# A change to a kernel

A Trainium2 kernel in raw Bass. Each change is traced through the code before it is run; then its result is given, and at the end why.

## The inputs

From the reference program:

~~~python
D_MODEL = 1024
BATCH = 1
SEQ = 1024
DEPTH = 1
DEC_BATCH = 1
DEC_SEQ = 32
PAST_LEN = 1024
CHUNK = 64
D_MIX = D_MODEL
D_RET = D_MIX // 2
H_RET = 4
DK_RET = D_RET // H_RET
DV_RET = DK_RET
D_CONV = D_MIX - D_RET
CONV_W = 3
D_IN = 4 * D_RET + 3 * D_CONV
ROPE_THETA = 10000.0
RMS_EPS = 1e-6
PEER_HEADS = 8
N_KEYS = 128
N_EXPERTS = N_KEYS * N_KEYS
PEER_TOPK = 16
D_KEY = 256
D_KEY_HALF = D_KEY // 2
PEER_BLOCK = 256
kernel_name = "hybrid_retention_shortconv_peer_stream_step"
_drawn_inputs = setup_inputs
def setup_inputs(seed: int = 0) -> dict:
    key = jax.random.key(seed)
    ks = jax.random.split(key, 16)
    nrm = jax.random.normal
    f32 = jnp.float32
    return {
        "x_prompt": nrm(ks[0], (BATCH, SEQ, D_MODEL), f32),
        "x_sample": nrm(ks[1], (DEC_BATCH, DEC_SEQ, D_MODEL), f32),
        "state_ret": nrm(ks[2], (DEPTH, DEC_BATCH, H_RET, DK_RET, DV_RET), f32),
        "state_conv": nrm(ks[3], (DEPTH, DEC_BATCH, CONV_W - 1, D_CONV), f32),
        "norm_mix_g": 1.0 + 0.02 * nrm(ks[4], (DEPTH, D_MODEL), f32),
        "w_in": nrm(ks[5], (DEPTH, D_MODEL, D_IN), f32) * D_MODEL ** -0.5,
        "conv_w": nrm(ks[6], (DEPTH, CONV_W, D_CONV), f32) * CONV_W ** -0.5,
        "w_out": nrm(ks[7], (DEPTH, D_MIX, D_MODEL), f32) * D_MIX ** -0.5,
        "norm_ffn_g": 1.0 + 0.02 * nrm(ks[8], (DEPTH, D_MODEL), f32),
        "peer_wq": nrm(ks[9], (DEPTH, D_MODEL, PEER_HEADS * D_KEY), f32) * D_MODEL ** -0.5,
        "peer_keys1": nrm(ks[10], (DEPTH, PEER_HEADS, N_KEYS, D_KEY_HALF), f32) * D_KEY_HALF ** -0.5,
        "peer_keys2": nrm(ks[11], (DEPTH, PEER_HEADS, N_KEYS, D_KEY_HALF), f32) * D_KEY_HALF ** -0.5,
        "peer_u": nrm(ks[12], (DEPTH, N_EXPERTS, D_MODEL), f32) * D_MODEL ** -0.5,
        "peer_v": nrm(ks[13], (DEPTH, N_EXPERTS, D_MODEL), f32) * PEER_HEADS ** -0.5,
        "norm_final_g": 1.0 + 0.02 * nrm(ks[14], (D_MODEL,), f32),
    }
def setup_inputs(seed=0):
    import zlib
    import numpy as np
    out = dict(_drawn_inputs(seed))
    spreads = {}
    factors = {'norm_ffn_g': 2.89, 'norm_final_g': 2.874}
    for name, (base, spread) in spreads.items():
        noise = np.random.default_rng([zlib.crc32(name.encode()), seed]).standard_normal(out[name].shape)
        drawn = base * np.exp(spread * noise) if base else spread * noise
        out[name] = __import__('jax').numpy.asarray(drawn.astype(out[name].dtype))
    for name, factor in factors.items():
        out[name] = (out[name] * factor).astype(out[name].dtype)
    return out
~~~

## The kernel

This version passes the check below. Parts that the changes do not touch are left out, as marked.

~~~python
from contextlib import ExitStack
import concourse.bass as bass
from concourse import mybir
F32 = mybir.dt.float32
I32 = mybir.dt.int32
U32 = mybir.dt.uint32
ALU = mybir.AluOpType
ACT = mybir.ActivationFunctionType
AX_X = mybir.AxisListType.X
P = 128
D = 1024
KC = D // P
SEQ = 1024
DEC = 32
TOK = SEQ + DEC
TILES = SEQ // P
H = 4
RET = H * P
CH = (D - RET) // P
PH = 8
BLK = 2 * PH
NK = 128
TOPK = 16
STEPS = PH * TOPK
QUADS = P // DEC
SAMPLE_STEPS = STEPS // QUADS
RING = 8
PAIR = 2
SLOTS = STEPS // PAIR
WQ_RES = 8
WBUF = 2
STREAMED = BLK - WQ_RES
TOK_A = P
TOK_C = TOK - TOK_A
UNIT = 256
RET_UNITS = 4 * RET // UNIT
CONV_UNITS = 3 * CH
UNITS = CONV_UNITS + RET_UNITS
EPS = 1e-6
LOWEST = -3.0e38
S_ROPE, S_KDECAY, S_QKT, S_SCORES, S_DECAYED, S_OUT, S_GATED, S_GATEDT = 2, 4, 5, 6, 7, 8, 9, 12
S_WOUT = 13
S_X1, S_XN, S_XNT = 21, 22, 23
S_QUERY = 25
S_TOP = 31
S_PAIRS = 47
S_BEST = 48
S_PICK = 56
# ... lines 49 to 63 left out
        self.before = {what: earlier.before[what] + earlier.per[what] if earlier else 0 for what in self.per}
        self.loads_before = [len(range(b, UNITS, earlier.buffers)) if earlier else 0 for b in range(buffers)]
        assert self.per["uses"] % 2 == 0 and self.conv_uses % 2 == 0
    def count(self, what, n=0):
        return self.before[what] + n
    def end(self, what):
        return self.count(what, self.per[what])
    def taken(self, q):
        who = "act" if self.by_act[q] else "dve"
        return who, sum(x == self.by_act[q] for x in self.by_act[:q + 1])
    def last_use(self, unit):
        return max(q for q, use in enumerate(self.uses) if use[0] == unit)
    def slot(self, q):
        return 1 + q * (SLOTS - 2) // len(self.uses)
GROUP_A = Group(0, [P], 4)
GROUP_C = Group(1, [P] * (TILES - 1) + [DEC], 2, GROUP_A)
def layer_kernel(nc, xT, x, w_ret, w_conv, w_out, wq, keysT, uv, g_mix, g_ffn, g_fin, conv_par,
                 ret_state, cos_sin, decay_p, decay_s, edge_p, edge_s, block_decay, ident, sel, iota,
                 y, out_ret_p, out_ret_s, out_conv_p, out_conv_s):
    proj = nc.dram_tensor("proj_scratch", (TOK, 4 * RET), F32).ap()
    convT = nc.dram_tensor("conv_scratch", (CH * P, TOK), F32).ap()
    with ExitStack() as ctx:
        def sb(name, shape, dt=F32):
            return ctx.enter_context(nc.sbuf_tensor(name, shape, dt))
        def sem(name):
            return ctx.enter_context(nc.semaphore(name))
        ring = sb("ring", [P, RING, 2 * D])
        arena = sb("arena", [P, 7680])
        w_out_sb = sb("w_out_sb", [P, KC, D])
        wq_sb = sb("wq_sb", [P, WQ_RES + WBUF, KC, P])
        keys_sb = sb("keys_sb", [P, BLK, NK])
        x1_next = sb("x1_next", [P, D])
        xn_next = sb("xn_next", [P, D])
        xn_cur = sb("xn_cur", [P, D])
        g_ffn_sb = sb("g_ffn_sb", [P, D])
        g_fin_sb = sb("g_fin_sb", [P, D])
        ident_sb = sb("ident_sb", [P, P])
        sel_sb = sb("sel_sb", [P, DEC])
        iota_sb = sb("iota_sb", [P, TOPK])
        decay_p_sb = sb("decay_p_sb", [P, H, P])
        decay_s_sb = sb("decay_s_sb", [DEC, H, DEC])
        edge_p_sb = sb("edge_p_sb", [P, 2, H])
        edge_s_sb = sb("edge_s_sb", [DEC, 2, H])
        cs_sb = sb("cs_sb", [P, 2, P])
        state = sb("state", [P, H, P])
        diag = sb("diag", [P, 2, PAIR, P])
        top_v = sb("top_v", [P, BLK, TOPK])
        top_i = sb("top_i", [P, BLK, TOPK], U32)
        idx_next = sb("idx_next", [P, STEPS], I32)
        idx_cur = sb("idx_cur", [P, STEPS], I32)
        gate_next = sb("gate_next", [P, PH, TOPK])
        gate_cur = sb("gate_cur", [P, STEPS])
        dots = sb("dots", [P, STEPS])
        weights = sb("weights", [P, STEPS])
        reduced = sb("reduced", [P, 2 * PH])
        stat = sb("stat", [P, 8])
        eps_sb = sb("eps_sb", [P, 1])
        g_mix_sb = sb("g_mix_sb", [P, KC])
        par = sb("par", [P, CH, 5])
        new_tail = sb("new_tail", [P, CH, 2, 2])
        flat = ring[:, :, :].rearrange("p r d -> p (r d)")
        xn_a = flat[:, 0:KC * TOK_A].rearrange("p (k t) -> p k t", k=KC)
        xn_c = flat[:, KC * TOK_A:KC * TOK].rearrange("p (k t) -> p k t", k=KC)
# ... lines 127 to 146 left out
        ret_sq = decayed
        ret_o = arena[:, 5120:5632].rearrange("p (h c) -> p h c", h=H)
        catT = arena[:, 5632:6656].rearrange("p (k c) -> p k c", k=KC)
        xnT = catT
        qT = arena[:, 6656:7680].rearrange("p (g b c) -> p g b c", g=2, b=4)
        pairs = arena[:, 0:2048].rearrange("p (h i j) -> p h i j", h=PH, i=TOPK)
        scores = arena[:, 2048:4096].rearrange("p (b n) -> p b n", b=BLK)
        onehot = arena[:, 2048:4096].rearrange("p (k j) -> p k j", j=TOPK)
        left = arena[:, 5120:5376]
        best_v = arena[:, 5376:5504].rearrange("p (h k) -> p h k", h=PH)
        best_i = arena[:, 5504:5632].bitcast(U32).rearrange("p (h k) -> p h k", h=PH)
        half_i = arena[:, 5632:5888].bitcast(U32).rearrange("p (s k) -> p s k", s=2)
        half_f = arena[:, 5888:6144].rearrange("p (s k) -> p s k", s=2)
        pick_f = arena[:, 6144:6400].rearrange("p (s k) -> p s k", s=2)
        top_f = arena[:, 6400:6656].rearrange("p (b k) -> p b k", b=BLK)
        y_sb = arena[:, 6656:7680]
        expert_sum = ctx.enter_context(nc.psum_tensor("expert_sum", [P, D], F32))
        x1_ps = ctx.enter_context(nc.psum_tensor("x1_ps", [P, D], F32))
        tp = ctx.enter_context(nc.psum_tensor("tp", [P, 2, 512], F32))
        mm = ctx.enter_context(nc.psum_tensor("mm", [P, 2, 512], F32))
        bank = [expert_sum[:, 0:512], expert_sum[:, 512:D]]
        rms_ps = [x1_ps[:, 0:512], x1_ps[:, 512:D], tp[:, 1, 0:DEC]]
        consts_in = sem("consts_in")
        eps_set = sem("eps_set")
        xT_in = sem("xT_in")
        g_mix_in = sem("g_mix_in")
        unit_in = [sem(f"unit_in{i}") for i in range(GROUP_A.buffers)]
        squared = sem("squared")
        summed = sem("summed")
        rooted = sem("rooted")
        normed = sem("normed")
        projected = sem("projected")
# ... lines 179 to 209 left out
        keyed = sem("keyed")
        keyed_copied = sem("keyed_copied")
        exp_in = sem("exp_in")
        exp_done = sem("exp_done")
        chosen = sem("chosen")
        mix_dve = sem("mix_dve")
        state_out = sem("state_out")
        landed = [sem(f"landed{i}") for i in range(RING)]
        slot_free = sem("slot_free")
        idx_copied = sem("idx_copied")
        xn_copied = sem("xn_copied")
        gate_copied = sem("gate_copied")
        dotted = sem("dotted")
        gelu_done = sem("gelu_done")
        weighed = sem("weighed")
        diag_ready = sem("diag_ready")
        sum_started = sem("sum_started")
        sum_squared = sem("sum_squared")
        sum_stat = sem("sum_stat")
        y_ready = sem("y_ready")
        y_out = sem("y_out")
        MIX_OPS = 148
        CHUNKS = [(0, 512), (512, 1024), (1024, TOK)]
        TAKEN = dict(act=act_took, dve=dve_took)
        CONSTS = [
            (g_ffn_sb[:, :], g_ffn), (g_fin_sb[:, :], g_fin),
            (ident_sb[:, :], ident), (sel_sb[:, :], sel), (iota_sb[:, :], iota),
            (decay_p_sb[:, :, :], decay_p), (decay_s_sb[:, :, :], decay_s), (edge_p_sb[:, :, :], edge_p),
            (edge_s_sb[:, :, :], edge_s), (keys_sb[:, :, :], keysT),
            (w_out_sb[:, :, :], w_out),
        ]
        pool_waited, dve_waited = sem("pool_waited"), sem("dve_waited")
        def wait(eng, s, value):
            if not isinstance(value, int) or value > 0:
                eng.wait_ge(s, value)
        def wait_apart(eng, s, value):
            if not isinstance(value, int) or value > 0:
                eng.wait_ge(s, value)
                eng.sem_inc(pool_waited if eng is nc.gpsimd else dve_waited, 1)
        def advance(program, slot):
            while program[1] <= slot:
                program[1] = next(program[0], SLOTS + 1)
        def started(generator):
            return [generator, -1]
        def together(*programs):
            programs = [started(p) for p in programs]
            for slot in range(SLOTS + 1):
                for p in programs:
                    advance(p, slot)
        def bc(ap, axis, n):
            ap = ap.unsqueeze(axis)
            shape = list(ap.shape)
            shape[axis] = n
            return ap.broadcast_to(shape)
        def projection_stored(eng, g):
            for q in stored_out:
                eng.wait_ge(q, 16 * g.end("tiles") // 2)
            eng.wait_ge(conv_out_done, 16 * g.end("blocks"))
        def unit_count(g, u):
            return 16 * (g.loads_before[u % g.buffers] + u // g.buffers + 1)
        block = ctx.enter_context(nc.Block())
        @block.sync
        def _(sp):
# ... lines 273 to 293 left out
            def load_tile(t, n):
                rows = bass.ds(t * P, P) if n == P else bass.ds(SEQ, n)
                yield 0
                wait(sp, chosen, t)
                wait(sp, sum_started, t)
                sp.dma_start(qkvg[0:n, :], proj[rows, :]).then_inc(tile_in, 16)
                sp.dma_start(cs_sb[0:n, :, :], cos_sin[rows, :, :]).then_inc(tile_in, 16)
                sp.dma_start(x1_next[0:n, :], x[rows, :]).then_inc(tile_in, 16)
                sp.dma_start(catT[:, H:, 0:n],
                             convT[:, rows].rearrange("(c p) t -> p c t", p=P)).then_inc(tile_in, 16)
                for i in range(STREAMED):
                    if i < WBUF:
                        wait(sp, query_blk, t * BLK)
                    else:
                        b = WQ_RES + i - WBUF
# ... lines 309 to 311 left out
            def store_tile(t, n):
                yield SLOTS
                sp.wait_ge(y_ready, t + 2)
                rows = bass.ds(t * P, P) if n == P else bass.ds(SEQ, n)
                sp.dma_start(y[rows, :], y_sb[0:n, :]).then_inc(y_out, 16)
            def first_tile():
                yield 0
                for dst, src in CONSTS:
                    sp.dma_start(dst, src).then_inc(consts_in, 16)
                projection_stored(sp, GROUP_A)
                sp.wait_ge(projected, GROUP_A.end("uses"))
                yield from load_tile(0, P)
# ... lines 324 to 332 left out
            with sp.Fori(0, TILES - 1) as t:
                together(load_tile(t + 1, P), store_tile(t, P))
            sp.wait_ge(chosen, TILES)
            sp.dma_start(out_ret_p, state[:, :, :]).then_inc(state_out, 16)
            sp.wait_ge(state_out, 16)
            sp.dma_start(state[:, :, :], ret_state).then_inc(state_out, 16)
            together(load_tile(TILES, DEC))
            sp.wait_ge(chosen, TILES + 1)
            sp.dma_start(out_ret_s, state[:, :, :]).then_inc(state_out, 16)
            together(store_tile(TILES - 1, P))
# ... lines 343 to 347 left out
        def _(pool):
            def gathers(base, ks):
                for k in ks:
                    wait_apart(pool, slot_free, base + k + 1)
                    pool.indirect_dma_start(ring[:, k % RING, :], None, uv,
                                            bass.IndirectOffsetOnAxis(ap=idx_cur[:, k:k + 1], axis=0)
                                            ).then_inc(landed[k % RING], 16)
            def take(t, i):
                half = slice(i * STEPS // 2, (i + 1) * STEPS // 2)
                pool.tensor_copy(idx_cur[:, half], idx_next[:, half]).then_inc(idx_copied, 1)
                wait_apart(pool, idx_copied, 2 * t + i + 1)
            with pool.Fori(0, TILES) as t:
                wait_apart(pool, chosen, t + 1)
                take(t, 0)
                gathers(t * STEPS, range(0, 2 * RING))
                take(t, 1)
                gathers(t * STEPS, range(2 * RING, STEPS))
            pool.wait_ge(idx_copied, 2 * TILES + QUADS)
            gathers(TILES * STEPS, range(SAMPLE_STEPS))
        @block.scalar
        def _(act):
            for k in range(KC):
                act.wait_ge(xT_in, 16 * 2 * KC)
                if k >= 2:
                    act.wait_ge(summed, k - 1)
                act.activation(squares[:, k % 2, 0:TOK_A], xn_a[:, k, :], ACT.Square).then_inc(squared, 1)
                act.activation(squares[:, k % 2, TOK_A:], xn_c[:, k, :], ACT.Square).then_inc(squared, 1)
            act.wait_ge(summed, KC)
            act.wait_ge(inits, 1)
            for (lo, hi), src in zip(CHUNKS, rms_ps):
                act.activation(rstd_all[:, lo:hi], src, ACT.Sqrt, bias=eps_sb[:, :], scale=1.0 / D).then_inc(rooted, 1)
            def projection(g):
                for q, (u, kind, i) in enumerate(g.uses):
                    if not g.by_act[q]:
                        continue
                    yield g.slot(q)
                    act.wait_ge(projected, g.count("uses", q + 1))
                    if kind == "C":
                        lo, hi = g.chunks[i]
                        if i == 0:
                            earlier = [p for p in range(q) if g.uses[p][1] == "h"]
                            wait(act, dve_took, g.count("dve", g.taken(earlier[-1])[1] if earlier else 0))
                        act.activation(gate_c[:, lo:hi], bank[q % 2][:, 0:hi - lo], ACT.Copy).then_inc(act_took, 1)
                        continue
                    m = g.tiles[i]
                    wait(act, stored_out[q % 2], 16 * ((g.count("tiles") + q - g.conv_uses) // 2))
                    act.activation(stored[0:m, q % 2, :], bank[q % 2][0:m, 0:UNIT], ACT.Copy).then_inc(act_took, 1)
                    act.wait_ge(act_took, g.count("act", g.taken(q)[1]))
                    row, col = (g.t0 + i) * P, (u - CONV_UNITS) * UNIT
                    act.dma_start(proj[row:row + m, col:col + UNIT], stored[0:m, q % 2, :]).then_inc(stored_out[q % 2], 16)
            def store_conv(g):
                for c in range(CH):
                    last = g.last_use(3 * c + 2)
                    yield g.slot(last + 2)
                    act.wait_ge(dve_took, g.count("dve", g.taken(last)[1]))
                    act.wait_ge(conv_ops, g.count("ops", (c + 1) * g.block_ops))
                    act.dma_start(convT[c * P:(c + 1) * P, g.t0 * P:g.t0 * P + g.tok],
                                  conv_out[:, 0:g.tok]).then_inc(conv_out_done, 16)
            together(projection(GROUP_A), store_conv(GROUP_A))
            def mixer(t, n):
                yield S_ROPE
                act.wait_ge(tile_in, 64 * (t + 1))
                act.activation(qkvg[0:n, 3 * RET:], qkvg[0:n, 3 * RET:], ACT.Silu).then_inc(silu_done, 1)
                yield S_QKT
                for i in range(2):
                    act.wait_ge(qkT_ready, t * 2 + i + 1)
                    act.activation(qkT[:, i * H:(i + 1) * H, 0:n],
                                   tp[:, i, :].rearrange("p (h c) -> p h c", h=H)[:, :, 0:n],
                                   ACT.Copy).then_inc(qkT_copied, 1)
                yield S_GATED + 1
                act.wait_ge(ret_squared, t + 1)
                act.activation(stat[0:n, 0:H], stat[0:n, 0:H], ACT.Sqrt, bias=eps_sb[0:n, :],
                               scale=1.0 / P).then_inc(ret_rooted, 1)
                yield S_GATEDT
                act.wait_ge(gatedT_ready, t + 1)
                act.activation(catT[:, 0:H, 0:n], mm[:, 0, :].rearrange("p (h c) -> p h c", h=H)[:, :, 0:n],
                               ACT.Copy).then_inc(gatedT_copied, 1)
                yield S_X1
                act.wait_ge(x1_ready, t + 1)
                wait(act, xn_copied, t)
                act.activation(xn_next[0:n, :], x1_next[0:n, :], ACT.Square,
                               accum_out=stat[0:n, 4:5]).then_inc(x1_squared, 1)
                act.wait_ge(x1_squared, 2 * t + 1)
                act.activation(stat[0:n, 4:5], stat[0:n, 4:5], ACT.Sqrt, bias=eps_sb[0:n, :],
                               scale=1.0 / D).then_inc(x1_squared, 1)
                yield S_XNT
                for i in range(2):
                    if i:
                        yield S_XNT + 1
                    act.wait_ge(xnT_ready, t * 2 + i + 1)
                    act.activation(xnT[:, i * 4:(i + 1) * 4, 0:n],
                                   tp[:, i, :].rearrange("p (h c) -> p h c", h=4)[:, :, 0:n],
                                   ACT.Copy).then_inc(xnT_copied, 1)
                for g in range(4):
                    yield S_QUERY + 4 * g + 3
                    act.wait_ge(query_blk, t * BLK + 4 * g + 4)
                    if g >= 2:
                        act.wait_ge(keyed, t * 4 + g - 1)
                    if g == 0:
                        wait(act, y_out, 16 * t)
                    act.activation(qT[:, g % 2, :, 0:n],
                                   mm[:, g % 2, :].rearrange("p (b c) -> p b c", b=4)[:, :, 0:n],
                                   ACT.Copy).then_inc(query_copied, 1)
                    yield S_QUERY + 4 * g + 5
                    act.wait_ge(keyed, t * 4 + g + 1)
                    act.activation(scores[0:n, 4 * g:4 * g + 4, :],
                                   tp[0:n, g % 2, :].rearrange("p (b c) -> p b c", b=4),
                                   ACT.Copy).then_inc(keyed_copied, 1)
                yield S_PICK + 1
                act.wait_ge(exp_in, t + 1)
                act.activation(gate_next[0:n], gate_next[0:n], ACT.Exp).then_inc(exp_done, 1)
            def experts(t, steps, n, *between):
                between = [started(p) for p in between]
                act.wait_ge(xn_ready, t + 1)
                if n == P:
                    act.activation(xn_cur[:, :], xn_next[:, :], ACT.Copy).then_inc(xn_copied, 1)
                else:
                    for q in range(QUADS):
                        act.activation(xn_cur[q * DEC:(q + 1) * DEC, :], xn_next[0:DEC, :],
                                       ACT.Copy).then_inc(xn_copied, 1)
                for s in range(steps // PAIR):
                    k = s * PAIR
                    act.wait_ge(dotted, t * STEPS + k + PAIR)
                    act.activation(dots[:, k:k + PAIR], dots[:, k:k + PAIR],
                                   ACT.Gelu_apprx_tanh).then_inc(gelu_done, 1)
                    for p in between:
                        advance(p, s)
                act.wait_ge(slot_free, RING + t * STEPS + steps)
                act.wait_ge(y_out, 16 * t + 16)
                act.activation(y_sb[0:n, :], expert_sum[0:n, :], ACT.Square,
                               accum_out=stat[0:n, 6:7]).then_inc(sum_squared, 1)
                act.wait_ge(sum_squared, 2 * t + 1)
                act.activation(stat[0:n, 6:7], stat[0:n, 6:7], ACT.Sqrt, bias=eps_sb[0:n, :],
                               scale=1.0 / D).then_inc(sum_squared, 1)
            together(mixer(0, P), projection(GROUP_C), store_conv(GROUP_C))
            projection_stored(act, GROUP_C)
            with act.Fori(0, TILES - 1) as t:
                experts(t, STEPS, P, mixer(t + 1, P))
            experts(TILES - 1, STEPS, P, mixer(TILES, DEC))
            experts(TILES, SAMPLE_STEPS, DEC)
        @block.tensor
        def _(pe):
            pe.wait_ge(normed, 1)
            for k in range(KC):
                pe.wait_ge(squared, 2 * k + 2)
# ... lines 493 to 496 left out
            def projection(g):
                xn = xn_c if g is GROUP_C else xn_a
                for q, (u, kind, i) in enumerate(g.uses):
                    yield g.slot(q)
                    if q == 0:
                        wait(pe, act_took, g.count("act"))
                        wait(pe, dve_took, g.count("dve"))
                    if q >= 2:
                        who, n = g.taken(q - 2)
                        pe.wait_ge(TAKEN[who], g.count(who, n))
                    if q == 0 or u != g.uses[q - 1][0]:
                        pe.wait_ge(unit_in[u % g.buffers], unit_count(g, u))
                    if kind == "tile":
                        w = units[u % g.buffers].rearrange("p (k n) -> p k n", k=KC)
                        m = g.tiles[i]
                        for k in range(KC):
                            ins = pe.matmul(bank[q % 2][0:m, 0:UNIT], xn[:, k, i * P:i * P + m], w[:, k, :],
                                            start=(k == 0), stop=(k == KC - 1))
                    else:
                        w = units[u % g.buffers][:, 0:KC * P].rearrange("p (k n) -> p k n", k=KC)
                        lo, hi = g.chunks[i]
                        for k in range(KC):
                            ins = pe.matmul(bank[q % 2][:, 0:hi - lo], w[:, k, :], xn[:, k, lo:hi],
                                            start=(k == 0), stop=(k == KC - 1))
                    ins.then_inc(projected, 1)
# ... lines 522 to 524 left out
            def mixer(t, n):
# ... lines 526 to 539 left out
                for h in range(H):
                    v = qkvg[0:n, 2 * RET + h * P:2 * RET + (h + 1) * P]
                    pe.matmul(mm[0:n, 1, h * P:(h + 1) * P], decayed[0:n, h, 0:n], v, start=True, stop=True)
                    pe.matmul(tp[0:n, 0, h * P:(h + 1) * P], qkT[:, h, 0:n], state[:, h, :], start=True, stop=True)
                    ins = pe.matmul(tp[:, 1, h * P:(h + 1) * P], k_dec[0:n, h, :], v, start=True, stop=True)
                ins.then_inc(ret_ready, 1)
                yield S_GATEDT
                pe.wait_ge(gated, t + 1)
                for h in range(H):
                    ins = pe.transpose(mm[:, 0, h * P:h * P + n], ret_o[0:n, h, :], ident_sb[0:n, 0:n])
                ins.then_inc(gatedT_ready, 1)
                for k in range(KC):
                    yield S_WOUT + k
                    if k == 0:
                        pe.wait_ge(gatedT_copied, t + 1)
                    for j in range(2):
                        ins = pe.matmul(x1_ps[0:n, j * 512:(j + 1) * 512], catT[:, k, 0:n],
                                        w_out_sb[:, k, j * 512:(j + 1) * 512], start=(k == 0), stop=(k == KC - 1))
                    ins.then_inc(wout_chunk, 1)
                yield S_XNT
                pe.wait_ge(xn_ready, t + 1)
                for i in range(2):
                    if i:
                        yield S_XNT + 1
                    for j in range(4):
                        k = 4 * i + j
                        ins = pe.transpose(tp[:, i, j * P:j * P + n], xn_next[0:n, k * P:(k + 1) * P],
                                           ident_sb[0:n, 0:n])
                    ins.then_inc(xnT_ready, 1)
                def w_of(b):
                    return wq_sb[:, b if b < WQ_RES else WQ_RES + (b - WQ_RES) % WBUF]
# ... lines 571 to 582 left out
                        break
                    if b == 0:
                        pe.wait_ge(xnT_copied, t * 2 + 2)
                    if j == 0 and g >= 2:
                        pe.wait_ge(query_copied, t * 4 + g - 1)
                    if b >= WQ_RES:
                        i = b - WQ_RES
                        pe.wait_ge(wbuf_in[i % WBUF], t * (16 * STREAMED // WBUF) + (i // WBUF + 1) * 16)
                    for k in range(KC):
                        ins = pe.matmul(mm[:, g % 2, j * P:j * P + n], w_of(b)[:, k, :], xnT[:, k, 0:n],
                                        start=(k == 0), stop=(k == KC - 1))
                    ins.then_inc(query_blk, 1)
            def experts(t, steps, n, *between):
                between = [started(p) for p in between]
                pe.wait_ge(xn_ready, t + 1)
                pe.wait_ge(y_ready, t + 1)
                for j in range(2):
                    ins = pe.matmul(expert_sum[0:n, j * 512:(j + 1) * 512], ident_sb[0:n, 0:n],
                                    x1_next[0:n, j * 512:(j + 1) * 512], start=True, stop=False,
                                    skip_group_check=True)
                ins.then_inc(sum_started, 1)
                for s in range(steps // PAIR):
                    pe.wait_ge(diag_ready, t * SLOTS + s + 1)
                    for i in range(PAIR):
                        k = s * PAIR + i
                        for j in range(2):
                            ins = pe.matmul(expert_sum[0:n, j * 512:(j + 1) * 512], diag[:, s % 2, i, 0:n],
                                            ring[:, k % RING, D + j * 512:D + (j + 1) * 512],
                                            start=False, stop=(k == steps - 1), skip_group_check=True)
                        ins.then_inc(slot_free, 1)
                    for p in between:
                        advance(p, s)
            together(mixer(0, P), projection(GROUP_C))
            pe.wait_ge(act_took, GROUP_C.end("act"))
            pe.wait_ge(dve_took, GROUP_C.end("dve"))
            pe.wait_ge(conv_out_done, 16 * GROUP_C.end("blocks"))
            pe.sem_inc(slot_free, RING)
            with pe.Fori(0, TILES - 1) as t:
                experts(t, STEPS, P, mixer(t + 1, P))
            experts(TILES - 1, STEPS, P, mixer(TILES, DEC))
            experts(TILES, SAMPLE_STEPS, DEC)
        @block.vector
        def _(dve):
            dve.sem_inc(y_ready, 1)
            dve.memset(ones, 1.0).then_inc(normed, 1)
            dve.memset(eps_sb[:, :], EPS).then_inc(inits, 1)
            dve.memset(state[:, :, :], 0.0).then_inc(inits, 1)
# ... lines 630 to 634 left out
            for k in range(KC):
                dve.scalar_tensor_tensor(xn_a[:, k, :], xn_a[:, k, :], g_mix_sb[:, k:k + 1], rstd_all[:, 0:TOK_A],
                                         ALU.mult, ALU.mult).then_inc(normed, 1)
            for k in range(KC):
                dve.scalar_tensor_tensor(xn_c[:, k, :], xn_c[:, k, :], g_mix_sb[:, k:k + 1], rstd_all[:, TOK_A:],
                                         ALU.mult, ALU.mult).then_inc(normed, 1)
            def projection(g):
                length = g.prompt + (2 + DEC if g.sample else 0)
                def pieces(lo, hi):
                    if not g.sample or hi <= g.prompt:
                        return [(lo, hi, 0)]
                    return [(lo, g.prompt, 0), (g.prompt, hi, 2)]
                for j in range(CH):
                    done = j * g.block_ops
                    at = {kind: [q for q, use in enumerate(g.uses) if use[:2] == (3 * j + i, kind)]
                          for i, kind in enumerate("ChB")}
                    yield g.slot(at["h"][0])
                    if j == 0:
                        dve.wait_ge(par_in, 16)
                        wait(dve, conv_ops, g.count("ops"))
                    dve.tensor_copy(taps[:, 0:2], new_tail[:, j, 0, :]).then_inc(conv_ops, 1)
                    done += 1
                    if g.sample:
                        dve.tensor_copy(taps[:, g.prompt + 2:g.prompt + 4], par[:, j, 3:5]).then_inc(conv_ops, 1)
                        done += 1
                    for (lo, hi), q, qc in zip(g.chunks, at["h"], at["C"]):
                        yield g.slot(q)
                        dve.wait_ge(projected, g.count("uses", q + 1))
                        dve.wait_ge(act_took, g.count("act", g.taken(qc)[1]))
                        for a, b, shift in pieces(lo, hi):
                            ins = dve.tensor_tensor(taps[:, 2 + a + shift:2 + b + shift],
                                                    bank[q % 2][:, a - lo:b - lo], gate_c[:, a:b], ALU.mult)
                            if b < hi:
                                ins.then_inc(conv_ops, 1)
                                done += 1
                        ins.then_inc(dve_took, 1)
                    dve.wait_ge(conv_ops, g.count("ops", done))
                    dve.wait_ge(dve_took, g.count("dve", g.taken(at["h"][-1])[1]))
                    for i in range(3):
                        w = par[:, j, i:i + 1]
                        if i == 0:
                            dve.tensor_scalar(conv_y[:, 0:length], taps[:, 0:length], w, None,
                                              ALU.mult).then_inc(conv_ops, 1)
                        else:
                            dve.scalar_tensor_tensor(conv_y[:, 0:length], taps[:, i:i + length], w,
                                                     conv_y[:, 0:length], ALU.mult, ALU.add).then_inc(conv_ops, 1)
                        done += 1
                        dve.wait_ge(conv_ops, g.count("ops", done))
                    dve.tensor_copy(new_tail[:, j, 0, :], taps[:, g.prompt:g.prompt + 2]).then_inc(conv_ops, 1)
                    done += 1
                    if g.sample:
                        dve.tensor_copy(new_tail[:, j, 1, :], taps[:, length:length + 2]).then_inc(conv_ops, 1)
                        done += 1
                    for (lo, hi), q in zip(g.chunks, at["B"]):
                        yield g.slot(q)
                        dve.wait_ge(projected, g.count("uses", q + 1))
                        if lo == 0:
                            wait(dve, conv_out_done, 16 * (g.count("blocks") + j))
                        for a, b, shift in pieces(lo, hi):
                            ins = dve.tensor_tensor(conv_out[:, a:b], bank[q % 2][:, a - lo:b - lo],
                                                    conv_y[:, a + shift:b + shift], ALU.mult)
                            if b < hi:
                                ins.then_inc(conv_ops, 1)
                                done += 1
                        ins.then_inc(dve_took, 1)
                    assert done == (j + 1) * g.block_ops, (done, g.block_ops)
            together(projection(GROUP_A))
            def mixer(t, n):
                done = [0]
                def op(ins):
                    ins.then_inc(mix_dve, 1)
                    done[0] += 1
                def settle(apart=False):
                    (wait_apart if apart else wait)(dve, mix_dve, t * MIX_OPS + done[0])
                edge = edge_p_sb if n == P else edge_s_sb
                decay = decay_p_sb if n == P else decay_s_sb
# ... lines 711 to 721 left out
                settle()
                dve.tensor_tensor(rot[0:n], rot[0:n], swap[0:n], ALU.add).then_inc(rotated, 1)
                yield S_KDECAY
                dve.wait_ge(rotated, t + 1)
# ... lines 726 to 729 left out
                if n == P:
                    dve.tensor_tensor(decayed[:, :, :], mm[:, 0, :].rearrange("p (h c) -> p h c", h=H),
                                      decay[:, :, :], ALU.mult).then_inc(decayed_ready, 1)
                else:
                    dve.wait_ge(state_out, 32)
                    dve.tensor_tensor(decayed[0:n, :, 0:n],
                                      mm[0:n, 0, :].rearrange("p (h c) -> p h c", h=H)[:, :, 0:n],
                                      decay[:, :, :], ALU.mult).then_inc(decayed_ready, 1)
                yield S_GATED
                dve.wait_ge(ret_ready, t + 1)
# ... lines 740 to 751 left out
                settle()
                dve.tensor_reduce(stat[0:n, 0:H], sq, AX_X, ALU.add).then_inc(ret_squared, 1)
                yield S_GATED + 2
                dve.wait_ge(ret_rooted, t + 1)
# ... lines 756 to 760 left out
                dve.tensor_tensor(o, o, qkvg[0:n, 3 * RET:].rearrange("p (h c) -> p h c", h=H),
                                  ALU.mult).then_inc(gated, 1)
                yield S_X1
                dve.wait_ge(wout_chunk, (t + 1) * KC)
                dve.tensor_tensor(x1_next[0:n, :], x1_next[0:n, :], x1_ps[0:n, :], ALU.add).then_inc(x1_ready, 1)
                yield S_XN
                dve.wait_ge(x1_squared, 2 * t + 2)
                op(dve.reciprocal(stat[0:n, 5:6], stat[0:n, 4:5]))
                settle()
                dve.scalar_tensor_tensor(xn_next[0:n, :], x1_next[0:n, :], stat[0:n, 5:6], g_ffn_sb[0:n, :],
                                         ALU.mult, ALU.mult).then_inc(xn_ready, 1)
                for b in range(BLK):
                    yield S_TOP + b
# ... lines 774 to 806 left out
                yield S_PICK
                wait(dve, gate_copied, t)
                dve.tensor_tensor(gate_next[0:n], best_v[0:n], best_v[0:n, :, 0:1].broadcast_to([n, PH, TOPK]),
                                  ALU.subtract).then_inc(exp_in, 1)
# ... lines 811 to 836 left out
                settle()
                wait(dve, idx_copied, 2 * t)
                dve.scalar_tensor_tensor(idx_next[0:n, :], pick_f[0:n, 0, :], float(NK), pick_f[0:n, 1, :],
                                         ALU.mult, ALU.add).then_inc(chosen, 1)
                assert done[0] == MIX_OPS, done[0]
            def experts(t, steps, n, *between):
                between = [started(p) for p in between]
                dve.wait_ge(chosen, t + 1)
                if n == P:
                    dve.tensor_copy(gate_cur[:, :], gate_next[:].rearrange("p h k -> p (h k)")).then_inc(gate_copied, 1)
                else:
                    gates = gate_next[:].rearrange("p h k -> p (h k)")
                    for q in range(QUADS):
                        rows, cols = slice(q * DEC, (q + 1) * DEC), slice(q * steps, (q + 1) * steps)
                        dve.tensor_copy(idx_cur[rows, 0:steps], idx_next[0:DEC, cols]).then_inc(idx_copied, 1)
                        dve.tensor_copy(gate_cur[rows, 0:steps], gates[0:DEC, cols]).then_inc(gate_copied, 1)
                copies = 1 if n == P else QUADS
                dve.wait_ge(gate_copied, t + copies)
                dve.wait_ge(xn_copied, t + copies)
                for s in range(steps // PAIR):
                    for i in range(PAIR):
                        k = s * PAIR + i
                        dve.wait_ge(landed[k % RING], t * 16 * (STEPS // RING) + 16 * (k // RING + 1))
                        u = ring[:, k % RING, 0:D]
                        dve.tensor_tensor_reduce(u, u, xn_cur[:, :], 1.0, 0.0, ALU.mult, ALU.add,
                                                 dots[:, k:k + 1]).then_inc(dotted, 1)
                    k = s * PAIR
                    dve.wait_ge(gelu_done, t * SLOTS + s + 1)
                    dve.tensor_tensor(weights[:, k:k + PAIR], dots[:, k:k + PAIR], gate_cur[:, k:k + PAIR],
                                      ALU.mult).then_inc(weighed, 1)
                    dve.wait_ge(weighed, t * SLOTS + s + 1)
                    eye = ident_sb if n == P else sel_sb
                    dve.wait_ge(slot_free, t * STEPS + (s - 1) * PAIR + RING)
                    dve.tensor_tensor(diag[:, s % 2, :, 0:n], bc(eye[:, 0:n], 1, PAIR),
                                      bc(weights[:, k:k + PAIR], 2, n), ALU.mult).then_inc(diag_ready, 1)
                    for p in between:
                        advance(p, s)
                dve.wait_ge(sum_squared, 2 * t + 2)
                dve.reciprocal(stat[0:n, 7:8], stat[0:n, 6:7]).then_inc(sum_stat, 1)
                dve.wait_ge(sum_stat, t + 1)
                dve.scalar_tensor_tensor(y_sb[0:n, :], expert_sum[0:n, :], stat[0:n, 7:8], g_fin_sb[0:n, :],
                                         ALU.mult, ALU.mult).then_inc(y_ready, 1)
            dve.wait_ge(consts_in, 16 * len(CONSTS))
            together(mixer(0, P), projection(GROUP_C))
            with dve.Fori(0, TILES - 1) as t:
                experts(t, STEPS, P, mixer(t + 1, P))
            experts(TILES - 1, STEPS, P, mixer(TILES, DEC))
            experts(TILES, SAMPLE_STEPS, DEC)
_OUTS = [("y", (TOK, D)), ("ret_p", (P, H, P)), ("ret_s", (P, H, P)), ("conv_p", (P, CH, 2)), ("conv_s", (P, CH, 2))]
def constants():
    import numpy as np
    f = np.float32
    half = P // 2
    inv = np.power(f(10000.0), -np.arange(half, dtype=f) / f(half)).astype(f)
    angle = (np.arange(TOK, dtype=f)[:, None] * inv[None, :]).astype(f)
    cos, sin = np.cos(angle).astype(f), np.sin(angle).astype(f)
    cos_sin = np.stack([np.concatenate([cos, cos], 1), np.concatenate([-sin, sin], 1)], 1)
    lg = np.log1p(-np.exp2(-5.0 - np.arange(H))).astype(f).astype(np.float64)
    scale = P ** -0.5
    def tables(n, chunk):
        i = np.arange(n)
        seen = (i[:, None] // chunk) <= (i[None, :] // chunk)
        decay = np.exp(lg[None, :, None] * np.abs(i[:, None] - i[None, :])[:, None, :]) * seen[:, None, :] * scale
        edge = np.stack([np.exp(lg[None, :] * (i[:, None] + 1.0)) * scale,
                         np.exp(lg[None, :] * (n - 1.0 - i[:, None]))], 1)
        return decay.astype(f), edge.astype(f), [float(v) for v in np.exp(lg * n)]
    dp, ep, cp = tables(P, 64)
    ds, es, cs = tables(DEC, DEC)
    eye = np.eye(P, dtype=f)
    sel = np.tile(np.eye(DEC, dtype=f), (QUADS, 1))
    iota = np.tile(np.arange(TOPK, dtype=f), (P, 1))
    return dict(cos_sin=cos_sin, decay_p=dp, decay_s=ds, edge_p=ep, edge_s=es, ident=eye, sel=sel, iota=iota), (cp, cs)
def kernel(x_prompt, x_sample, state_ret, state_conv, norm_mix_g, w_in, conv_w, w_out, norm_ffn_g, peer_wq,
# ... lines 910 to 921 left out
    def by_channel(v):
        return v.reshape(-1, CH, P).transpose(2, 1, 0)
# ... lines 924 to 939 left out
    for name, v in data.items():
        v = np.ascontiguousarray(v)
        arrays[f"in_{name}"] = v
        aps[name] = nc.dram_tensor(f"in_{name}", v.shape, mybir.dt.from_np(v.dtype), kind="ExternalInput").ap()
    outs = [nc.dram_tensor(f"out_{n}", s, F32, kind="ExternalOutput").ap() for n, s in _OUTS]
# ... lines 945 to 948 left out
    def ret(v):
        return v.transpose(1, 0, 2)[None, None]
    def conv(v):
        return v.transpose(2, 1, 0).reshape(1, 1, 2, CH * P)
# ... lines 953 to 955 left out
~~~

## The check

Each version is built for the chip and then run in the instruction-level simulator with its race detector on. The run must end, and the outputs must be finite and agree with the reference within bounds. A version can fail by a data race, a semaphore race, a deadlock, NaN or inf, wrong values, a read of memory that it has not written, or a refusal by the build. The simulator fills memory that was never written with NaN and refuses most reads of bytes that still belong to an earlier tile.

## Change 1, to the kernel above

~~~diff
--- before.py
+++ after.py
@@ -106,7 +106,6 @@
         edge_s_sb = sb("edge_s_sb", [DEC, 2, H])
         cs_sb = sb("cs_sb", [P, 2, P])
         state = sb("state", [P, H, P])
-        diag = sb("diag", [P, 2, PAIR, P])
         top_v = sb("top_v", [P, BLK, TOPK])
         top_i = sb("top_i", [P, BLK, TOPK], U32)
         idx_next = sb("idx_next", [P, STEPS], I32)
@@ -160,6 +159,7 @@
         pick_f = arena[:, 6144:6400].rearrange("p (s k) -> p s k", s=2)
         top_f = arena[:, 6400:6656].rearrange("p (b k) -> p b k", b=BLK)
         y_sb = arena[:, 6656:7680]
+        sum_T = arena[:, 2048:3072].rearrange("p (k t) -> p k t", k=KC)
         expert_sum = ctx.enter_context(nc.psum_tensor("expert_sum", [P, D], F32))
         x1_ps = ctx.enter_context(nc.psum_tensor("x1_ps", [P, D], F32))
         tp = ctx.enter_context(nc.psum_tensor("tp", [P, 2, 512], F32))
@@ -222,7 +222,10 @@
         dotted = sem("dotted")
         gelu_done = sem("gelu_done")
         weighed = sem("weighed")
-        diag_ready = sem("diag_ready")
+        scaled = sem("scaled")
+        sum_copied = sem("sum_copied")
+        sum_back = sem("sum_back")
+        folded = sem("folded")
         sum_started = sem("sum_started")
         sum_squared = sem("sum_squared")
         sum_stat = sem("sum_stat")
@@ -366,6 +369,7 @@
             gathers(TILES * STEPS, range(SAMPLE_STEPS))
         @block.scalar
         def _(act):
+            act.sem_inc(sum_copied, 1)
             for k in range(KC):
                 act.wait_ge(xT_in, 16 * 2 * KC)
                 if k >= 2:
@@ -465,16 +469,26 @@
                     for q in range(QUADS):
                         act.activation(xn_cur[q * DEC:(q + 1) * DEC, :], xn_next[0:DEC, :],
                                        ACT.Copy).then_inc(xn_copied, 1)
-                for s in range(steps // PAIR):
-                    k = s * PAIR
-                    act.wait_ge(dotted, t * STEPS + k + PAIR)
-                    act.activation(dots[:, k:k + PAIR], dots[:, k:k + PAIR],
-                                   ACT.Gelu_apprx_tanh).then_inc(gelu_done, 1)
-                    for p in between:
-                        advance(p, s)
+                def scale(k):
+                    act.wait_ge(weighed, t * STEPS + k + 1)
+                    v = ring[:, k % RING, D:2 * D]
+                    act.activation(v, v, ACT.Copy, scale=weights[:, k:k + 1]).then_inc(scaled, 1)
+                for k in range(steps):
+                    act.wait_ge(dotted, t * STEPS + k + 1)
+                    act.activation(dots[:, k:k + 1], dots[:, k:k + 1], ACT.Gelu_apprx_tanh).then_inc(gelu_done, 1)
+                    if k:
+                        scale(k - 1)
+                    if k % PAIR == PAIR - 1:
+                        for p in between:
+                            advance(p, k // PAIR)
+                scale(steps - 1)
                 act.wait_ge(slot_free, RING + t * STEPS + steps)
+                act.wait_ge(chosen, t + 2 if n == P else t + 1)
+                summed_T = expert_sum[:, :].rearrange("p (k t) -> p k t", k=KC)
+                act.activation(sum_T[:, :, :], summed_T, ACT.Copy).then_inc(sum_copied, 1)
+                act.wait_ge(sum_back, t + 1)
                 act.wait_ge(y_out, 16 * t + 16)
-                act.activation(y_sb[0:n, :], expert_sum[0:n, :], ACT.Square,
+                act.activation(y_sb[0:n, :], x1_ps[0:n, :], ACT.Square,
                                accum_out=stat[0:n, 6:7]).then_inc(sum_squared, 1)
                 act.wait_ge(sum_squared, 2 * t + 1)
                 act.activation(stat[0:n, 6:7], stat[0:n, 6:7], ACT.Sqrt, bias=eps_sb[0:n, :],
@@ -552,6 +566,7 @@
                     yield S_WOUT + k
                     if k == 0:
                         pe.wait_ge(gatedT_copied, t + 1)
+                        wait(pe, y_ready, t)
                     for j in range(2):
                         ins = pe.matmul(x1_ps[0:n, j * 512:(j + 1) * 512], catT[:, k, 0:n],
                                         w_out_sb[:, k, j * 512:(j + 1) * 512], start=(k == 0), stop=(k == KC - 1))
@@ -595,23 +610,28 @@
             def experts(t, steps, n, *between):
                 between = [started(p) for p in between]
                 pe.wait_ge(xn_ready, t + 1)
-                pe.wait_ge(y_ready, t + 1)
-                for j in range(2):
-                    ins = pe.matmul(expert_sum[0:n, j * 512:(j + 1) * 512], ident_sb[0:n, 0:n],
-                                    x1_next[0:n, j * 512:(j + 1) * 512], start=True, stop=False,
+                pe.wait_ge(sum_copied, t + 1)
+                for c in range(KC):
+                    ins = pe.matmul(expert_sum[:, c * P:c * P + n], x1_next[0:n, c * P:(c + 1) * P],
+                                    ident_sb[0:n, 0:n], is_transpose=True, start=(c % 4 == 0), stop=False,
                                     skip_group_check=True)
                 ins.then_inc(sum_started, 1)
-                for s in range(steps // PAIR):
-                    pe.wait_ge(diag_ready, t * SLOTS + s + 1)
-                    for i in range(PAIR):
-                        k = s * PAIR + i
-                        for j in range(2):
-                            ins = pe.matmul(expert_sum[0:n, j * 512:(j + 1) * 512], diag[:, s % 2, i, 0:n],
-                                            ring[:, k % RING, D + j * 512:D + (j + 1) * 512],
-                                            start=False, stop=(k == steps - 1), skip_group_check=True)
-                        ins.then_inc(slot_free, 1)
-                    for p in between:
-                        advance(p, s)
+                for k in range(steps):
+                    pe.wait_ge(scaled, t * STEPS + k + 1)
+                    for c in range(KC):
+                        ins = pe.matmul(expert_sum[:, c * P:(c + 1) * P], ring[:, k % RING, D + c * P:D + (c + 1) * P],
+                                        ident_sb[:, :], is_transpose=True, start=False, stop=(k == steps - 1),
+                                        skip_group_check=True)
+                    ins.then_inc(slot_free, 1)
+                    if k % PAIR == PAIR - 1:
+                        for p in between:
+                            advance(p, k // PAIR)
+                pe.wait_ge(sum_copied, t + 2)
+                if n < P:
+                    pe.wait_ge(folded, 1)
+                for c in range(KC):
+                    ins = pe.transpose(x1_ps[0:n, c * P:(c + 1) * P], sum_T[:, c, 0:n], ident_sb[:, :])
+                ins.then_inc(sum_back, 1)
             together(mixer(0, P), projection(GROUP_C))
             pe.wait_ge(act_took, GROUP_C.end("act"))
             pe.wait_ge(dve_took, GROUP_C.end("dve"))
@@ -853,28 +873,29 @@
                 copies = 1 if n == P else QUADS
                 dve.wait_ge(gate_copied, t + copies)
                 dve.wait_ge(xn_copied, t + copies)
-                for s in range(steps // PAIR):
-                    for i in range(PAIR):
-                        k = s * PAIR + i
-                        dve.wait_ge(landed[k % RING], t * 16 * (STEPS // RING) + 16 * (k // RING + 1))
-                        u = ring[:, k % RING, 0:D]
-                        dve.tensor_tensor_reduce(u, u, xn_cur[:, :], 1.0, 0.0, ALU.mult, ALU.add,
-                                                 dots[:, k:k + 1]).then_inc(dotted, 1)
-                    k = s * PAIR
-                    dve.wait_ge(gelu_done, t * SLOTS + s + 1)
-                    dve.tensor_tensor(weights[:, k:k + PAIR], dots[:, k:k + PAIR], gate_cur[:, k:k + PAIR],
+                def weigh(k):
+                    dve.wait_ge(gelu_done, t * STEPS + k + 1)
+                    dve.tensor_tensor(weights[:, k:k + 1], dots[:, k:k + 1], gate_cur[:, k:k + 1],
                                       ALU.mult).then_inc(weighed, 1)
-                    dve.wait_ge(weighed, t * SLOTS + s + 1)
-                    eye = ident_sb if n == P else sel_sb
-                    dve.wait_ge(slot_free, t * STEPS + (s - 1) * PAIR + RING)
-                    dve.tensor_tensor(diag[:, s % 2, :, 0:n], bc(eye[:, 0:n], 1, PAIR),
-                                      bc(weights[:, k:k + PAIR], 2, n), ALU.mult).then_inc(diag_ready, 1)
-                    for p in between:
-                        advance(p, s)
+                for k in range(steps):
+                    dve.wait_ge(landed[k % RING], t * 16 * (STEPS // RING) + 16 * (k // RING + 1))
+                    u = ring[:, k % RING, 0:D]
+                    dve.tensor_tensor_reduce(u, u, xn_cur[:, :], 1.0, 0.0, ALU.mult, ALU.add,
+                                             dots[:, k:k + 1]).then_inc(dotted, 1)
+                    if k:
+                        weigh(k - 1)
+                    if k % PAIR == PAIR - 1:
+                        for p in between:
+                            advance(p, k // PAIR)
+                weigh(steps - 1)
+                if n < P:
+                    dve.wait_ge(sum_copied, t + 2)
+                    quads = sum_T[:, :, :].rearrange("p k (q i) -> p k i q", q=QUADS)
+                    dve.tensor_reduce(sum_T[:, :, 0:n], quads, AX_X, ALU.add).then_inc(folded, 1)
                 dve.wait_ge(sum_squared, 2 * t + 2)
                 dve.reciprocal(stat[0:n, 7:8], stat[0:n, 6:7]).then_inc(sum_stat, 1)
                 dve.wait_ge(sum_stat, t + 1)
-                dve.scalar_tensor_tensor(y_sb[0:n, :], expert_sum[0:n, :], stat[0:n, 7:8], g_fin_sb[0:n, :],
+                dve.scalar_tensor_tensor(y_sb[0:n, :], x1_ps[0:n, :], stat[0:n, 7:8], g_fin_sb[0:n, :],
                                          ALU.mult, ALU.mult).then_inc(y_ready, 1)
             dve.wait_ge(consts_in, 16 * len(CONSTS))
             together(mixer(0, P), projection(GROUP_C))
~~~

### Trace

1. Hunks in order.
- `diag` (SBUF, [P, 2, PAIR, P]) is removed.
- `sum_T` is added on arena columns 2048:3072, inside `scores` and `onehot`.
- Semaphore `diag_ready` gives way to `scaled`, `sum_copied`, `sum_back` and `folded`.
- ACT gains `sem_inc(sum_copied, 1)`.
- ACT `experts` goes from one Gelu per pair to one per step. It gains `scale(k)` on `ring[:, k % RING, D:2 * D]`, a copy of `expert_sum` to `sum_T`, and a square that reads `x1_ps`.
- PE `mixer` gains `wait(pe, y_ready, t)` before the output projection.
- PE `experts` transposes into `expert_sum` with `is_transpose=True`, waits on `scaled`, and ends with transposes of `sum_T` into `x1_ps`.
- DVE `experts` weighs each step one step late, folds `sum_T` for the sample tile, and reads `x1_ps` for `y_sb`.

2. Start values. ACT's increment makes `sum_copied` 1, and PE at t = 0 waits for `sum_copied` of t + 1 = 1, so it passes. At t = 1 it waits for 2, which ACT reaches with its copy of tile 0. All increments of `sum_copied` come from ACT. `scaled` starts at 0, and PE at k = 0 waits for 1.

3. Do the accumulation bits suit the new layout? For c = 0 and c = 4 `start` is true, one for each 2 KiB bank (512 fp32, four blocks of 128). The Trainium skill's PSUM page says that a first matmul clears the bits of its whole bank and quadrants, and that a later write without the flag overwrites where the bit is clear. So c = 1, 2, 3 overwrite, as intended. For the sample tile only columns c*128 to c*128+31 receive x1; the remaining columns have clear bits and are overwritten by the first expert. That page denies accumulation to transposes of 1- or 2-byte elements; these are fp32. It does not state outright that an fp32 transpose adds, so that remains a risk of its own.

4. The weight chain. DVE runs dot k, then `weigh(k - 1)`; ACT runs Gelu k, then `scale(k - 1)`. At k = 0: dot 0 gives `dotted` 1 and Gelu 0 gives `gelu_done` 1. At k = 1: dot 1, then `weigh(0)` waits for `gelu_done` 1 and makes `weighed` 1; ACT does Gelu 1, then `scale(0)` waits for `weighed` 1 and makes `scaled` 1. PE step 0 can then run. These steps alone form no cycle.

5. Can a gather overwrite a slot too soon? The pool waits for `slot_free` of base + k + 1, with RING given at the start. PE's increment for step k follows `scaled` k + 1, which follows `weighed` k + 1, which follows the dot. Both halves of the slot are therefore finished with. Closed by `pe.wait_ge(scaled, t * STEPS + k + 1)`.

6. The lag changes where ACT and DVE call the mixer relative to their scales and weighs. ACT calls `advance(p, k // PAIR)` at odd k. At k = 2s + 1 its queue holds Gelu 0 to 2s + 1 and only scales 0 to 2s, so `scaled` can be at most t*STEPS + 2s + 1. PE calls `advance(p, s)` after step k = 2s + 1, whose first line waits for `scaled` of t*STEPS + 2s + 2. That last increment is `scale(2s + 1)`, which ACT issues in its iteration k = 2s + 2, after its own mixer section s. Does any ACT mixer section wait for a PE section in the same slot?

7. Test with s = 12, t = 0. ACT's `yield S_GATEDT` is slot 12, followed by `act.wait_ge(gatedT_ready, t + 1)`. The mixer here is `mixer(t + 1, P)`, so the value is 2. PE's mixer also has `yield S_GATEDT`, followed by its wait on `gated` and `ins.then_inc(gatedT_ready, 1)`. Both are in slot 12, since `advance` runs a section when the yielded number is at most the slot.

8. ACT at k = 25: Gelu 25, `scale(24)`, so `scaled` is 25; then section 12, where it waits for `gatedT_ready` 2. PE at k = 25 waits for `scaled` 26 before its transposes and before `advance(p, 12)`. `scale(25)` comes only at ACT's k = 26, behind the blocked wait. The PSUM page gives ScalarE a strict FIFO queue, and the semaphore wait is in ACT's stream ahead of the scale. So ACT waits for PE and PE for ACT.

9. Could `gatedT_ready` already be 2? `mixer(0, P)` ran before the loop and gave one increment; the second comes from `mixer(1, P)`, whose transposes are the ones in question. Nothing else printed increments it. Could PE have run section 12 earlier? Only `advance(p, 12)` reaches a yield of 12, after step 25. The cycle therefore stands. In the older code ACT's section s came after Gelu of the whole pair, and `diag_ready` came from DVE without further ACT work, so this cycle is new.

10. Other slots with the same shape: `S_XNT` = 23 has ACT waiting for `xnT_ready`, incremented by PE in the same slot. `S_QKT` may block sooner, but PE's section there is in lines left out. A wait one slot back is harmless: PE's section s - 1 needs `scale(2s - 1)`, issued at ACT's k = 2s.

11. The tail of `experts`. `sum_T` lies under `scores`, and ACT waits for `chosen` of t + 2 before writing it, which is after DVE's last mixer operation on `onehot`. The reuse of `x1_ps` by the next output projection is held by `wait(pe, y_ready, t)`. Neither place is reached at t = 0 if step 8 holds.

12. Operands: the scale `weights[:, k:k + 1]` is a [P, 1] per-partition operand, which the ScalarE page allows; whether the builder takes it with `ACT.Copy` is not stated. The identity operand and the [128, 128] outputs fit in one bank each. DVE's fold reads and writes overlapping parts of `sum_T`, a value risk for the sample tile only, long after the stop.

13. Weighing: the ACT and PE cycle of steps 6 to 9 depends on no timing and occurs in the first loop trip, by step 25 at the latest. The accumulation of fp32 transposes and the in-place fold would show later, and a builder refusal is only a possibility. The forecast is a deadlock.

Verdict before the run: it deadlocks (chance of passing: 4 in 100).

### Result

The version deadlocked.

~~~text
DeadlockException: Deadlock detected!
simulate(): machine quiescent with 25 timeline(s) still parked — deadlock:
  core 0 I-1968: parked on SemWait { wait: SyncWait { sync_type: semaphore, id: 125, ant_name: Some("qkT_ready"), wait_mode: sem_ge_reg, wait_value: None, wait_reg: Some("Activation_tmp_1965") }, receive_overhead_ns: 8 }
  core 0 I-232: parked on SemWait { wait: SyncWait { sync_type: semaphore, id: 144, ant_name: Some("query_blk"), wait_mode: sem_ge_reg, wait_value: None, wait_reg: Some("SP_tmp_229") }, receive_overhead_ns: 0 }
  core 0 I-461: parked on SemWait { wait: SyncWait { sync_type: semaphore, id: 161, ant_name: Some("slot_free"), wait_mode: sem_ge_reg, wait_value: None, wait_reg: Some("Pool_tmp_458") }, receive_overhead_ns: 8 }
  core 0 I-4862: parked on SemWait { wait: SyncWait { sync_type: semaphore, id: 168, ant_name: Some("scaled"), wait_mode: sem_ge_reg, wait_value: None, wait_reg: Some("PE_tmp_4859") }, receive_overhead_ns: 29 }
[cut]
~~~

## Trying a fix

Step 6 found it, and step 10 the earlier slot: Activation parks on `qkT_ready` (`S_QKT` = 5) after `scale(10)`, while PE parks on `scaled`, likely for 12. Sections must follow their pair's last scale; DVE's must follow `weigh(2s + 1)`, which that scale needs.

~~~diff
--- before.py
+++ after.py
@@ -479,8 +479,10 @@
                     if k:
                         scale(k - 1)
-                    if k % PAIR == PAIR - 1:
+                    if k and k % PAIR == 0:
                         for p in between:
-                            advance(p, k // PAIR)
+                            advance(p, k // PAIR - 1)
                 scale(steps - 1)
+                for p in between:
+                    advance(p, steps // PAIR - 1)
                 act.wait_ge(slot_free, RING + t * STEPS + steps)
                 act.wait_ge(chosen, t + 2 if n == P else t + 1)
@@ -885,8 +887,10 @@
                     if k:
                         weigh(k - 1)
-                    if k % PAIR == PAIR - 1:
+                    if k and k % PAIR == 0:
                         for p in between:
-                            advance(p, k // PAIR)
+                            advance(p, k // PAIR - 1)
                 weigh(steps - 1)
+                for p in between:
+                    advance(p, steps // PAIR - 1)
                 if n < P:
                     dve.wait_ge(sum_copied, t + 2)
~~~

Section s on ACT and DVE now follows all work that PE needs for steps 2s and 2s + 1. Dot 2s + 2, which Gelu 2s + 2 needs, also precedes DVE's section s, so no section waits behind itself. Section 63 runs after the last scale or weigh. No count or space changes. The main remaining risk is wrong values from accumulating fp32 transposes or from the scaled copy, which the deadlock would have hidden. Chance of passing: 72 in 100.

The patched version stopped with an error in the simulator.

~~~text
RuntimeError: an output partially overlaps an input of the same instruction, and the engine reads and writes as it goes rather than reading the whole input first, so it would read bytes it has already written. Use disjoint tensors, an exact alias, or a layout whose writes trail its reads.
~~~

### A second try, on top of the first

The first fault is likely gone: the run no longer reports a deadlock, and a fault that it hid now shows. The message names no instruction, but the fold fits, as step 12 feared: `dve.tensor_reduce(sum_T[:, :, 0:n], quads, AX_X, ALU.add)` writes columns 0 to 31 of each block of 128, while `quads` reads all 128. That is a partial overlap, neither disjoint nor an exact alias. Change 1's own in-place scale, `activation(v, v, ...)`, and Gelu are exact aliases. The fold needs its own 8 * 32 = 256 columns. Arena columns 3072:3328 lie outside `sum_T` but under `scores` and `onehot`, which are dead after `chosen` reaches 9. The final transposes must then read that place for the sample tile; `folded` still orders them.

~~~diff
--- before.py
+++ after.py
@@ -161,4 +161,5 @@
         y_sb = arena[:, 6656:7680]
         sum_T = arena[:, 2048:3072].rearrange("p (k t) -> p k t", k=KC)
+        sum_fold = arena[:, 3072:3328].rearrange("p (k t) -> p k t", k=KC)
         expert_sum = ctx.enter_context(nc.psum_tensor("expert_sum", [P, D], F32))
         x1_ps = ctx.enter_context(nc.psum_tensor("x1_ps", [P, D], F32))
@@ -633,5 +634,6 @@
                     pe.wait_ge(folded, 1)
                 for c in range(KC):
-                    ins = pe.transpose(x1_ps[0:n, c * P:(c + 1) * P], sum_T[:, c, 0:n], ident_sb[:, :])
+                    ins = pe.transpose(x1_ps[0:n, c * P:(c + 1) * P],
+                                       (sum_T if n == P else sum_fold)[:, c, 0:n], ident_sb[:, :])
                 ins.then_inc(sum_back, 1)
             together(mixer(0, P), projection(GROUP_C))
@@ -896,5 +898,5 @@
                     dve.wait_ge(sum_copied, t + 2)
                     quads = sum_T[:, :, :].rearrange("p k (q i) -> p k i q", q=QUADS)
-                    dve.tensor_reduce(sum_T[:, :, 0:n], quads, AX_X, ALU.add).then_inc(folded, 1)
+                    dve.tensor_reduce(sum_fold[:, :, :], quads, AX_X, ALU.add).then_inc(folded, 1)
                 dve.wait_ge(sum_squared, 2 * t + 2)
                 dve.reciprocal(stat[0:n, 7:8], stat[0:n, 6:7]).then_inc(sum_stat, 1)
~~~

Output and input of the fold are now disjoint, and the shapes stay [P, 8, 32] from [P, 8, 32, 4]. The view takes no new SBUF. No mixer runs beside the sample tile, so nothing printed touches columns 3072 to 3327 after `chosen` reaches 9. PE waits for `folded` before reading them. What remains is the numeric risk: fp32 transposes must add onto `expert_sum`, and the scaled copy must honour its per-partition scale. Chance of passing: 77 in 100.

The patched version passed the check.

The run confirms that the delayed sections end the cycle and the disjoint fold ends the overlap. It was not run on a chip. The first try takes slot 5 from the parked wait: the PE section that raises `qkT_ready` is in lines left out. "DVE's must follow `weigh(2s + 1)`" overstates by the printed lines: no printed DVE wait is shown to need ACT's or PE's section of the same slot. PE's yield for `ret_ready` and several DVE waits are left out, and no run tested that hunk alone. Sections need not follow the pair's last scale: by the printed waits, PE's could move earlier instead. The second patch may only satisfy the check. In the printed views column i of a block is read only for output i, so writes made in that order would trail their reads; no run showed the old fold's values.

## Why change 1 failed

Waits on each engine's stream run in order: where ACT's section s waits on PE's section s, the ACT work that PE needs before its section must stand ahead of ACT's section. The rule comes from the code. Before the change `diag_ready` came from DVE after the whole pair's Gelu, and needed no ACT work that stood behind section s. A chip would hang too: the skill pages describe an unsatisfiable set of semaphore waits as a hang. The second rule is the simulator's: in an instruction like this fold, it refuses a partial overlap of output and input, unless it finds that the writes trail the reads.

The trace in hindsight. Steps 6 to 8 decided it and hold. The slot worked out, 12, is never reached: the park on `qkT_ready` points to slot 5, which step 10 allowed ("may block sooner") but left to unprinted lines. Step 11 is false for the sample tile: "ACT waits for `chosen` of t + 2" holds only for `n == P`; otherwise the code waits for t + 1. Step 12 saw the fold's overlap but called it "a value risk"; the first try's run stopped with an error over such an overlap, and the patched version folds into `sum_fold`. Step 12 also places the identity operand in a bank: `ident_sb` is in SBUF, and only the outputs lie in PSUM. The pass of the patched version settles, in the simulator only, that fp32 transposes accumulate. That the builder takes the [P, 1] scale with `ACT.Copy` was shown by change 1's own run, which reached the simulator.

To carry over. When work on one engine is delayed by a step while other work is interleaved at fixed slots, check for each slot whether the peer needs the delayed instruction before it reaches the section that this engine waits on.
